# A change to a kernel

A Trainium2 kernel in raw Bass. Each change is traced through the code before it is run; then its result is given, and at the end why.

## The inputs

From the reference program:

~~~python
D_MODEL = 2048
BATCH = 1
SEQ = 512
DEPTH = 1
GRID_W = 64
CTX_LEN = 256
EPS = 1e-6
N_MOD = 6
M_HEADS = 4
M_HEAD_DIM = 256
M_WIDTH = M_HEADS * M_HEAD_DIM
M_CHUNK = 64
M_GATES = 4 * M_HEADS
M_COLS = 4 * M_WIDTH + M_GATES
CV_WIDTH = D_MODEL - M_WIDTH
CV_KSIZE = 31
CV_COLS = 2 * CV_WIDTH
D_MIX = M_WIDTH + CV_WIDTH
N_COLS = M_COLS + CV_COLS
PEER_HEADS = 8
PEER_NKEYS = 128
PEER_EXPERTS = PEER_NKEYS * PEER_NKEYS
PEER_QDIM = 256
PEER_HALF = PEER_QDIM // 2
PEER_TOPK = 16
PEER_BLOCK = 128
kernel_name = 'hybrid_mlstm_conformer_peer_dit'
_drawn_inputs = setup_inputs
def setup_inputs(seed: int = 0) -> dict:
    key = jax.random.key(seed)
    ks = jax.random.split(key, 24)
    D = D_MODEL
    def nrm(k, shape, s):
        return jax.random.normal(k, shape, jnp.float32) * s
    gate_base = jnp.concatenate([jnp.zeros((M_HEADS,), jnp.float32), jnp.linspace(3.0, 6.0, M_HEADS, dtype=jnp.float32),
                                 jnp.zeros((M_HEADS,), jnp.float32), jnp.linspace(3.0, 6.0, M_HEADS, dtype=jnp.float32)])
    return {
        'x': nrm(ks[0], (BATCH, SEQ, D), 1.0),
        'c': nrm(ks[1], (BATCH, D), 1.0),
        'ctx': nrm(ks[2], (BATCH, CTX_LEN, D), 1.0),
        'c_ctx': nrm(ks[3], (D,), 1.0),
        'w_mod': nrm(ks[4], (DEPTH, D, N_MOD * D), 0.5 * D ** -0.5),
        'b_mod': nrm(ks[5], (DEPTH, N_MOD * D), 0.02),
        'g_mix': 1.0 + nrm(ks[6], (DEPTH, D), 0.02),
        'g_ffn': 1.0 + nrm(ks[7], (DEPTH, D), 0.02),
        'w_in': nrm(ks[8], (DEPTH, D, N_COLS), D ** -0.5),
        'b_gate': gate_base + nrm(ks[9], (DEPTH, M_GATES), 0.1),
        'g_mhn': 1.0 + nrm(ks[10], (DEPTH, M_WIDTH), 0.02),
        'conv_w': nrm(ks[11], (DEPTH, CV_KSIZE, CV_WIDTH), CV_KSIZE ** -0.5),
        'conv_b': nrm(ks[12], (DEPTH, CV_WIDTH), 0.02),
        'cn_g': 1.0 + nrm(ks[13], (DEPTH, CV_WIDTH), 0.02),
        'cn_b': nrm(ks[14], (DEPTH, CV_WIDTH), 0.02),
        'w_out': nrm(ks[15], (DEPTH, D_MIX, D), D_MIX ** -0.5),
        'w_query': nrm(ks[16], (DEPTH, D, PEER_HEADS * PEER_QDIM), D ** -0.5),
        'sub_keys': nrm(ks[17], (DEPTH, 2, PEER_NKEYS, PEER_HALF), PEER_HALF ** -0.5),
        'u_emb': nrm(ks[18], (DEPTH, PEER_EXPERTS, D), D ** -0.5),
        'v_emb': nrm(ks[19], (DEPTH, PEER_EXPERTS, D), 1.0),
        'g_final': 1.0 + nrm(ks[20], (D,), 0.02),
    }
def setup_inputs(seed=0):
    import zlib
    import numpy as np
    out = dict(_drawn_inputs(seed))
    spreads = {}
    factors = {'g_mix': 3.34,
     'g_mhn': 67.899,
     'conv_b': 4.159,
     'cn_g': 56.284,
     'cn_b': 60.404,
     'g_final': 23.435,
     'g_ffn': 11.752}
    for name, (base, spread) in spreads.items():
        noise = np.random.default_rng([zlib.crc32(name.encode()), seed]).standard_normal(out[name].shape)
        drawn = base * np.exp(spread * noise) if base else spread * noise
        out[name] = __import__('jax').numpy.asarray(drawn.astype(out[name].dtype))
    for name, factor in factors.items():
        out[name] = (out[name] * factor).astype(out[name].dtype)
    return out
~~~

## The kernel

This version passes the check below. Parts that the changes do not touch are left out, as marked.

~~~python
import concourse.bass as bass
from concourse import mybir
from contextlib import ExitStack
F32 = mybir.dt.float32
F32R = mybir.dt.float32r
BF16 = mybir.dt.bfloat16
U32 = mybir.dt.uint32
ALU = mybir.AluOpType
ACT = mybir.ActivationFunctionType
AX = mybir.AxisListType
P = 128
D = 2048
KT = D // P
T = 512
# ... lines 15 to 17 left out
NB = 512
QT = KT // 4
GRID_W, ROWS = 64, T // 64
EPS = 1e-6
HEADS, HD = 4, 256
MW = HEADS * HD
# ... lines 24 to 26 left out
CW = D - MW
# ... lines 28 to 37 left out
JD = LT - 1
TD = JD * P
CHUNKS = TD // CHUNK
GROUP = 4
GROUPS = NK // GROUP
PRE = 44
# ... lines 44 to 53 stand in the diff
def row_used(n):
    return n + 1 + max(0, n // 8 - 1)
def ring_place(r):
    if r < WO_R:
        return r % 3, MOD1 + r // 3 - (2 if r % 3 == 0 else 1)
    return (r - WO_R) % 4, WO[(r - WO_R) % 4] + (r - WO_R) // 4
# ... lines 60 to 69 stand in the diff
def hybrid_layer(nc, x, c, ctx_in, c_ctx, w_mod, b_mod, g_mix, g_ffn, w_in, w_gate, b_gate, g_mhn, conv_w, conv_b,
                 cn_g, cn_b, w_out, w_query, keys_t, u_t, u_rows, v_t, v_rows, g_final, out):
    mod_dram = nc.dram_tensor("mod_rows", [4 * D], F32)
    part_dram = nc.dram_tensor("mod_row_parts", [4, 4 * D], F32)
# ... lines 74 to 76 left out
    v_dram = nc.dram_tensor("v", [P, 6, HEADS, HD], F32)
# ... lines 78 to 80 left out
    with ExitStack() as ctx:
# ... lines 82 to 86 left out
        mean_w = region("mean_w", P)[:, :]
# ... lines 88 to 98 left out
        with ExitStack() as mixer:
            low = region("low", 28696, mixer)
            top = region("top", 12312, mixer)
            conv_col = region("conv_col", CTILES * TAPS, mixer)[:, :]
            chan_col = region("chan_col", 32, mixer)[:, :]
            c_silu = region("c_silu", 32, mixer)[:, :]
# ... lines 105 to 109 left out
            row_place = region("m_rows", T, mixer)[:, :]
            col_place = region("gate_cols", 10 * 64, mixer)[:, :]
# ... lines 112 to 153 left out
        with ExitStack() as sweep:
            acc = region("acc", JD * D, sweep)[:, :].rearrange("p (j n) -> p j n", j=JD)
# ... lines 156 to 163 left out
        ring = R0.rearrange("p (q k n) -> p q k n", q=4, n=NB)
# ... lines 165 to 196 left out
        v_aug = low[:, 8192:14360].rearrange("p (s h e) -> p s h e", s=6, h=HEADS)
        probT = low[:, 14360:20504].rearrange("p (d s t) -> p d s t", d=2, t=T)
        row_buf_c = low[:, 21528:22552].rearrange("p (b n) -> p b n", b=2)
        kT = low[:, 22552:28696].rearrange("p (f t) -> p f t", t=L)
        oT = top[:, 0:4096].rearrange("p (f t) -> p f t", t=T)
        h_sum = top[:, 8216:12312].rearrange("p (j h e) -> p j h e", j=LT, h=HEADS)
        m_rows = row_place[0:64, :]
        g_col = col_place[:, 0:384].rearrange("p (s r) -> p s r", r=64)
# ... lines 205 to 210 stand in the diff
        square2_out = top[:, 10264:10264 + T]
        h2_sparse = top[:, 10264:12312]
        rstd_diag = tiny[:, 2240:2752].rearrange("p (i t) -> p i t", i=LT)
# ... lines 214 to 222 left out
        ga2_part = [small[:, i * NB:(i + 1) * NB] for i in range(3)] + [ga2_last]
# ... lines 224 to 239 left out
        bank = ctx.enter_context(nc.psum_tensor("bank", [P, 8, 512], F32))
# ... lines 241 to 249 left out
        quarter_full = [sem(f"quarter_full{q}") for q in range(4)]
# ... lines 251 to 264 left out
        spill_stored = sem("spill_stored")
        ln_squared = sem("ln_squared")
        ln_std_made = sem("ln_std_made")
        gate_nat = sem("gate_nat")
# ... lines 269 to 271 left out
        qk_loaded = [sem(f"qk_loaded{h}") for h in range(HEADS)]
        row_full = [sem(f"row_full{h}") for h in range(2)]
        row_added = sem("row_added")
        row_taken = sem("row_taken")
        row_meaned = sem("row_meaned")
        v_loaded = [sem(f"v_loaded{h}") for h in range(HEADS)]
# ... lines 278 to 314 left out
        mrow_made = sem("mrow_made")
        mrow_stored = [sem(f"mrow_stored{b}") for b in range(2)]
# ... lines 317 to 386 left out
        def split_hi(act, r):
            if r < FIRST:
                act.wait_ge(first_full[r % 2], 16 * (r // 2 + 1))
            else:
                at, loads = ring_place(r)
                act.wait_ge(quarter_full[at], 16 * (loads + 1))
            if r >= 2:
                act.wait_ge(quarter_used, weights_used(r - 2))
            nc.scalar.activation(weight_slot(r).bitcast(F32R), weight_words(r), ACT.Copy).then_inc(whi_made, 1)
# ... lines 396 to 401 left out
        def _(sp):
            def part(w, b, q):
                return w[b, q, :, :].rearrange("p (k n) -> p k n", n=NB)
            def load(at, src):
                sp.dma_start(ring[:, at, :, :], src).then_inc(quarter_full[at], 16)
# ... lines 407 to 433 left out
            def in_load(r):
                weight_load(r, part(w_in, r // 4, r % 4))
            def row_halves(r):
                b, q = r // 4, r % 4
                for h in range(2):
                    if r == 0:
                        sp.wait_ge(quarter_used, row_used(31))
                    else:
                        sp.wait_ge(row_added, 4 * (r - 1) + 2 * (h + 1))
                    sp.dma_start(ring[:, 3, 2 * h:2 * h + 2, :],
                                 part(w_mod, 8 + b, q)[:, 2 * h:2 * h + 2, :])\
                      .then_inc(row_full[h], 16)
            in_load(4)
# ... lines 447 to 449 left out
            in_load(5)
            in_load(6)
            row_halves(0)
# ... lines 453 to 470 stand in the diff
                sp.dma_start(qT[:, 2 * h:2 * h + 2, :], q_dram[:, 2 * h:2 * h + 2, :]).then_inc(qk_loaded[h], 16)
                sp.dma_start(kT[:, 2 * h:2 * h + 2, :], k_dram[:, 2 * h:2 * h + 2, :]).then_inc(qk_loaded[h], 16)
# ... lines 473 to 488 stand in the diff
                for q in range(4):
                    weight_load(WO_R + 4 * b + q, part(w_out, b, (q + 2) % 4))
            for r in range(U0):
# ... lines 492 to 495 left out
                else:
                    sp.wait_ge(split_made, 2 * (r - 3))
                    sp.dma_start(ring[:, q, :, :], part(w_query, b, q)).then_inc(quarter_full[q], 16)
            with sp.Fori(0, NK // 4) as i:
                for q in range(4):
                    sp.wait_ge(split_made, i * 8 + 2 * (U0 + q - 3))
                    sp.dma_start(ring[:, q, :, :].rearrange("p k n -> p (k n)"),
                                 u_t[bass.ds(i * 4 + q, 1), :, :].rearrange("a p n -> p (a n)"))\
                      .then_inc(quarter_full[q], 16)
            def v_load(unit, group, q):
                sp.wait_ge(split_made, unit * 2 + 2 * (V0 - 3))
                sp.dma_start(ring[:, q, :, :].rearrange("p k n -> p (k n)"),
                             v_t[bass.ds(group, 1), q, :, :].rearrange("g p n -> p (g n)"))\
                  .then_inc(quarter_full[q], 16)
# ... lines 510 to 547 left out
            for j in range(JD):
                for h in range(2):
                    at = slice(h * 1024, (h + 1) * 1024)
                    sp.wait_ge(y_made, 2 * j + h + 2)
                    sp.dma_start(out[0, j * P:(j + 1) * P, at], acc[:, j, at]).then_inc(out_stored, 16)
            sp.wait_ge(out_stored, 16 * (1 + 2 * JD))
        @block.gpsimd
        def _(pool):
            nc.gpsimd.memset(ident, 0.0).then_inc(consts_made, 1)
            nc.gpsimd.memset(mask, 0.0).then_inc(consts_made, 1)
            nc.gpsimd.memset(mean_w, 1.0 / CW).then_inc(consts_made, 1)
# ... lines 559 to 569 left out
            def glu_product(half, c, dst):
                nc.gpsimd.tensor_tensor(out=dst, in0=glu[:, 0, c, :].rearrange("p (r w) -> p r w", w=GRID_W),
                                        in1=glu[:, 1, c, :].rearrange("p (r w) -> p r w", w=GRID_W),
                                        op=ALU.mult).then_inc(glu_used, 1)
            for r in range(WO_R):
# ... lines 575 to 580 left out
                if r == 8:
                    pool.wait_ge(tr_free, 4 * (LT + CT))
                    nc.gpsimd.memset(top[:, 0:4 * UPW], 0.0).then_inc(consts_made, 1)
# ... lines 584 to 608 left out
            for h in range(HEADS):
                pool.wait_ge(s_copied, 6 * (h + 1))
                for s in range(6):
                    hi = T if s >= LT else (s + 1) * P
                    pool.wait_ge(w_made, 12 * h + 6 + s + 1)
                    nc.gpsimd.tensor_tensor(probT[:, 1, s, 0:hi], probT[:, 1, s, 0:hi], scoreT[:, s, 0:hi],
                                            op=ALU.mult).then_inc(p_back_made, 1)
# ... lines 616 to 620 left out
                for f in range(4 * n, 4 * n + 4):
                    conv_rest(f)
                split_lo(pool, WO_R + n)
# ... lines 624 to 631 stand in the diff
            pool.dma_start(row_parts[32:64], part_dram[:, 2 * D:].rearrange("j (r n) -> r j n", n=P))\
                .then_inc(parts_loaded, 16)
# ... lines 634 to 679 left out
        def _(act):
# ... lines 681 to 702 left out
            def transposed(i, g):
                n = 4 * i + g
                act.wait_ge(tr_full, n + 1)
                nc.scalar.activation(xT[:, 4 * g:4 * g + 4, i * P:(i + 1) * P],
                                     bank[:, g if i < LT else (n - 4 * LT) % 3, :].rearrange("p (k t) -> p k t", k=4),
                                     ACT.Copy).then_inc(tr_free, 1)
            def rows_copied(i):
                act.wait_ge(quarter_used, row_used(4 * i + 3))
                nc.scalar.activation(row_buf_a[:, i % 2, :], bank[:, 4 + i % 2, :], ACT.Copy).then_inc(row_copied, 1)
            def token_hi(k):
                act.wait_ge(modulated1, k + 1)
                nc.scalar.activation(hT_hi[:, k, 0:T].bitcast(F32R), xT[:, k, 0:T], ACT.Copy).then_inc(h_hi, 1)
            def context_hi(k):
                act.wait_ge(modulated1, KT + k + 1)
                nc.scalar.activation(hT_hi[:, k, T:L].bitcast(F32R), xT[:, k, T:L], ACT.Copy).then_inc(h_hi, 1)
# ... lines 718 to 738 left out
            act.dma_start(gate_b, b_gate[0, :].unsqueeze(1)).then_inc(rows_loaded, 16)
            def take_rows(b):
                act.wait_ge(row_added, 16 * (b + 1))
                if b >= 4:
                    act.wait_ge(mrow_stored[0], 16)
                nc.scalar.activation(row_acc[b % 4], bank[:, 3 + 4 * (b % 2), :], ACT.Copy).then_inc(row_taken, 1)
            def store_rows(g):
                act.wait_ge(row_meaned, g + 1)
                nc.scalar.activation(row_place, bank[:, 2 + 4 * g, :], ACT.Copy, scale=float(CW)).then_inc(mrow_made, 1)
# ... lines 748 to 759 stand in the diff
                if e:
                    act.wait_ge(spill_stored, 16 * e)
            def empty_set(j):
                s = 4 * (j % 2)
                src = bank[:, s:s + 4, :]
                if j < 4:
                    if j == 2:
                        act.wait_ge(glu_used, 4)
                    nc.scalar.activation(glu[:, j % 2, :, :], src, ACT.Sigmoid if j % 2 else ACT.Copy)\
# ... lines 769 to 774 left out
                if j < 6:
                    nc.scalar.activation(buf, src, ACT.Copy, scale=HD ** -0.5).then_inc(set_free, 1)
# ... lines 777 to 780 left out
                act.dma_start(dst[:, 4 * (j % 2):4 * (j % 2) + 4, :], buf).then_inc(spill_stored, 16)
            for j in range(PAIRED):
                for q in range(4):
# ... lines 784 to 798 left out
                            take_rows(j - 1)
                    if q == 3:
# ... lines 801 to 806 stand in the diff
                    if n >= 2:
                        dst, src = spill_v[:, b, :], bank[:, b, :]
# ... lines 809 to 813 left out
                    nc.scalar.activation(dst, src, ACT.Copy).then_inc(kv_free, 1)
                act.wait_ge(kv_free, 6 * (n + 1))
                if n < 2:
                    act.dma_start(k_dram[:, 4 * n:4 * n + 4, :], spill_k[n]).then_inc(spill_stored, 16)
                else:
                    act.dma_start(v_dram[:, :, 2 * n - 4:2 * n - 2, :].rearrange("p s h e -> p s (h e)"), spill_v)\
                       .then_inc(spill_stored, 16)
            def gate_steps(step):
                if step == 0:
# ... lines 823 to 825 left out
                    nc.scalar.activation(gates_in[:, C:L], bank[0:GATES, 6, :], ACT.Identity, bias=gate_b)\
                        .then_inc(gate_nat, 1)
                    nc.scalar.activation(gates_in[:, 0:C], bank[0:GATES, 7, 0:C], ACT.Identity, bias=gate_b)\
                        .then_inc(gate_nat, 1)
                    act.wait_ge(gate_nat, 2)
# ... lines 831 to 835 left out
                elif step == 1:
# ... lines 837 to 847 left out
                    nc.scalar.activation(grow[3], grow[2], ACT.Exp, scale=-1.0).then_inc(gate_act, 1)
                    act.wait_ge(gate_act, 2)
                    nc.scalar.activation(grow[4], grow[3], ACT.Ln, bias=one_col[0:64, :]).then_inc(gate_act, 1)
                elif step == 2:
                    act.wait_ge(gate_dve, 5)
                    nc.scalar.activation(grow[1], grow[2], ACT.Exp, scale=-1.0).then_inc(gate_act, 1)
            for n in range(4):
                for q in range(4):
# ... lines 856 to 871 left out
                    if n == 3 and q == 0:
                        act.wait_ge(ln_scaled, 8)
                        for f in range(CTILES):
                            nc.scalar.activation(convT[:, f, :], convT[:, f, :], ACT.Silu,
                                                 bias=chan_col[:, 8 + f:9 + f], scale=chan_col[:, f:f + 1])\
# ... lines 877 to 882 stand in the diff
            nc.scalar.activation(e_col, bank[:, 7, 0:256].rearrange("p (s r) -> p s r", r=64), ACT.Copy)\
                .then_inc(set_free, 1)
            for h in range(HEADS):
                for s in range(6):
# ... lines 887 to 890 left out
                    nc.scalar.activation(scoreT[:, s, :], bank[:, s % 2, :], ACT.Copy).then_inc(s_copied, 1)
                for d in range(2):
# ... lines 893 to 896 left out
                    for s in range(6):
                        g = g_col[:, s, r:r + 1]
                        if s >= LT:
                            last = nc.scalar.activation(probT[:, d, s, :], bank[:, 2 + d, :], ACT.Exp, bias=g,
                                                        scale=-1.0)
                        else:
                            lo, hi = ((s + 1) * P, T) if d == 0 else (0, s * P)
                            if hi > lo:
                                nc.scalar.activation(probT[:, d, s, lo:hi], bank[:, 2 + d, lo:hi], ACT.Exp, bias=g,
                                                     scale=-1.0)
# ... lines 907 to 914 stand in the diff
                                     ring[:, q, :, :].rearrange("p k n -> p (k n)")[:, at], ACT.Copy)\
                    .then_inc(hi_made, 1)
            act.wait_ge(conv_done, 8)
            for f in range(CTILES):
                nc.scalar.activation(mix_hi[:, 8 + f, :].bitcast(F32R), convT[:, f, :], ACT.Copy)\
                    .then_inc(conv_hi, 1)
            act.wait_ge(p_made, 6 * HEADS)
            act.wait_ge(p_back_made, 6 * HEADS)
# ... lines 923 to 925 left out
            nc.scalar.activation(hrms, hssq, ACT.Sqrt, bias=eps_col, scale=1.0 / HD).then_inc(h_rms, 1)
            act.wait_ge(quarter_used, weights_used(WO_R))
            split_hi(act, WO_R + 2)
            for f in range(8):
                act.wait_ge(ht_mixed, f + 1)
                nc.scalar.activation(mix_hi[:, f, :].bitcast(F32R), oT[:, f, :], ACT.Copy).then_inc(ht_hi, 1)
# ... lines 932 to 949 left out
            act.wait_ge(quarter_full[0], landed[0] + 16)
# ... lines 951 to 953 left out
            for j in range(LT):
                square2(j, 3, 24 + 2 * j + 2)
                act.wait_ge(x2_squared, 12 + j + 1)
                nc.scalar.activation(rms2[:, j:j + 1], hssq[:, 4 * j + 3:4 * j + 4], ACT.Sqrt, bias=ssq2[:, j:j + 1],
                                     scale=1.0 / D).then_inc(x2_rms, 1)
            def h2_part(k):
                act.wait_ge(tr2_full, k + 1)
                nc.scalar.activation(h2_hi[:, k, :, :].bitcast(F32R),
                                     bank[:, k % 4, :].rearrange("p (j t) -> p j t", j=LT), ACT.Identity,
                                     bias=h2_shift[:, k:k + 1], scale=h2_scale[:, k:k + 1]).then_inc(tr2_hi, 1)
            def copy_query(b):
                s = 4 - 4 * (b % 2)
                nc.scalar.activation(query[:, b % 2, :, :], bank[:, s:s + 4, :], ACT.Copy).then_inc(q_copied, 1)
# ... lines 967 to 975 left out
            def copy_h2():
                act.wait_ge(score_copied, 4)
                nc.scalar.activation(bank_rows[:, D - P:D], iota, ACT.Copy).then_inc(h2s_made, 1)
                nc.scalar.activation(bank_rows[:, 0:D - P], h2_sparse[:, 0:D - P], ACT.Copy).then_inc(h2s_made, 1)
                nc.scalar.activation(h2_last, h2_sparse[:, D - P:D], ACT.Copy).then_inc(h2s_made, 1)
            for k in range(3):
                h2_part(k)
            act.wait_ge(quarter_full[1], landed[1] + 16)
# ... lines 984 to 1105 left out
        def _(dve):
            dve.sem_inc(mod_bank_free, 2)
            dve.wait_ge(csig_made, 1)
            nc.vector.tensor_tensor(c_silu, bank[:, 0, 0:32], c_sig, ALU.mult).then_inc(dve_a, 1)
            dve.wait_ge(dve_a, 1)
            nc.vector.tensor_copy(c_rep.rearrange("p k (v r) -> p k v r", v=2),
                                  c_silu.rearrange("p (v k) -> p k v", v=2).unsqueeze(3)
                                  .to_broadcast([P, KT, 2, 16])).then_inc(crep_made, 1)
# ... lines 1114 to 1116 left out
            def normalise(i):
# ... lines 1118 to 1120 left out
                nc.vector.tensor_scalar(x_slot[i], x_slot[i], rstd[:, i:i + 1], None, ALU.mult).then_inc(h_made, 1)
# ... lines 1122 to 1129 left out
            def modulate(k, v, at):
                nc.vector.tensor_scalar(xT[:, k, at], xT[:, k, at], mod_col[:, KT + k, v:v + 1], mod_col[:, k, v:v + 1],
                                        ALU.mult, ALU.add).then_inc(modulated1, 1)
# ... lines 1133 to 1136 left out
            for i in range(8):
# ... lines 1138 to 1146 left out
                scale = mod_col[:, KT + 4 * p:KT + 4 * p + 4, :]
                dve.wait_ge(mod_bank_free, 2 + i + 1)
                nc.vector.scalar_tensor_tensor(scale, scale, 1.0,
                                               mix_col[:, 32 + 4 * p:36 + 4 * p].unsqueeze(2).to_broadcast([P, 4, 2]),
                                               ALU.add, ALU.mult).then_inc(dve_a, 1)
# ... lines 1152 to 1167 left out
            def sum_rows(r):
# ... lines 1169 to 1172 left out
                for kk in range(QT):
                    if kk % 2 == 0:
                        dve.wait_ge(row_full[kk // 2], 16 * (r + 1))
                    factor = c_silu[:, q * QT + kk:q * QT + kk + 1]
                    if q == 0 and kk == 0:
                        nc.vector.tensor_scalar(rows, ring[:, 3, kk, :], factor, None, ALU.mult).then_inc(row_added, 1)
                        continue
# ... lines 1180 to 1185 stand in the diff
                turn_at[n] = t
                n += {20: 2, 31: 3}.get(t, 6 if t < 4 * PAIRED else 14)
            def conv_turn(n):
# ... lines 1189 to 1192 left out
                if t - 5 < 4 * PAIRED:
# ... lines 1194 to 1203 left out
            for pair in range(CTILES // 2):
                dve.wait_ge(glu_done, pair + 1)
                for tap in range(TAPS):
                    for cc in range(2):
# ... lines 1208 to 1213 left out
                        if tap == 0:
                            nc.vector.tensor_scalar(y, u, w, chan_col[:, 16 + f:17 + f], ALU.mult, ALU.add)\
                                .then_inc(conv_step, 1)
                        else:
                            dve.wait_ge(conv_step, n - 1)
                            nc.vector.scalar_tensor_tensor(y, u, w, y, ALU.mult, ALU.add).then_inc(conv_step, 1)
# ... lines 1220 to 1223 left out
                .then_inc(gate_split_made, 1)
            dve.wait_ge(conv_step, 8 * TAPS)
# ... lines 1226 to 1231 stand in the diff
                    .then_inc(ln_step, 1)
# ... lines 1233 to 1238 stand in the diff
            for f in range(CTILES):
                nc.vector.tensor_tensor(convT[:, f, :], convT[:, f, :], ln_inv, ALU.mult)\
# ... lines 1241 to 1246 stand in the diff
            dve.wait_ge(gate_dve, 1)
            nc.vector.tensor_tensor_scan(grow[3], one_col[0:64, :].to_broadcast([64, L]), grow[5], 0.0, ALU.mult,
                                         ALU.add).then_inc(gate_dve, 1)
# ... lines 1250 to 1254 left out
            nc.vector.tensor_tensor(grow[2], grow[3], grow[5], ALU.add).then_inc(gate_dve, 1)
            dve.wait_ge(gate_act, 4)
            for d in range(2):
                r = slice(32 * d, 32 * d + 32)
# ... lines 1259 to 1266 stand in the diff
                nc.vector.tensor_copy(m_hi.bitcast(F32R), grow[5][r, C:L]).then_inc(gate_dve, 1)
                nc.vector.tensor_copy(g_c, grow[4][r, 0:C])
# ... lines 1269 to 1275 left out
            for r in range(8):
                col = 32 * (r // HEADS) + r % HEADS
                last = nc.vector.tensor_tensor(pick[:, r, :].bitcast(F32R), ident[:, col:col + 1].to_broadcast([P, P]),
# ... lines 1279 to 1291 left out
            def product(h, s):
# ... lines 1293 to 1295 left out
                nc.vector.tensor_tensor(probT[:, 0, s, lo:T], probT[:, 0, s, lo:T], scoreT[:, s, lo:T],
                                        ALU.mult).then_inc(p_made, 1)
# ... lines 1298 to 1306 left out
            dve.wait_ge(set_free, 2 + PAIRED + 2)
# ... lines 1308 to 1310 left out
            for h in range(HEADS):
# ... lines 1312 to 1318 left out
                for d in range(2):
                    for j in range(LT):
# ... lines 1321 to 1336 left out
                        if d == 0:
                            nc.vector.tensor_scalar(hs, nb[:, 0:HD], inverse, None, ALU.mult).then_inc(num_free, 1)
# ... lines 1339 to 1356 left out
            for j in range(1, 4):
                nc.vector.tensor_tensor(row_parts[32:64, 0, :], row_parts[32:64, 0, :], row_parts[32:64, j, :], ALU.add)\
                    .then_inc(rows_summed, 1)
                dve.wait_ge(rows_summed, j)
            nc.vector.tensor_tensor(bias_rows, bias_rows, row_parts[:, 0, :], ALU.add).then_inc(rows_summed, 1)
# ... lines 1362 to 1364 left out
                    .then_inc(ht_lo, 1)
            for f in range(8):
# ... lines 1367 to 1374 stand in the diff
                    mixed_rest(f - 1)
            mixed_rest(7)
            dve.wait_ge(cols_full, 1)
            nc.vector.scalar_tensor_tensor(h2_scale, bank[:, 7, 32:48], 1.0, ffn_col, ALU.add, ALU.mult)
# ... lines 1379 to 1381 left out
            def gate_out(b, j):
                nc.vector.tensor_tensor(bank[:, 4 * (b % 2) + j, :], bank[:, 4 * (b % 2) + j, :],
                                        ga1_row[:, b * NB:(b + 1) * NB], ALU.mult).then_inc(wo_step, 1)
            def add_out(b, j):
                part = x2[:, j, b * NB:(b + 1) * NB]
                nc.vector.tensor_tensor(part, part, bank[:, 4 * (b % 2) + j, :], ALU.add).then_inc(wo_step, 1)
# ... lines 1388 to 1404 left out
            nc.vector.tensor_scalar(ssq2, ssq2, 1.0 / D, EPS, ALU.mult, ALU.add).then_inc(a2_made, 1)
# ... lines 1406 to 1424 left out
            for k in range(KT):
# ... lines 1426 to 1432 left out
                if k == 4:
                    nc.vector.scalar_tensor_tensor(h2_sparse, x2[:, LT - 1, :], rstd2[:, LT - 1:LT], sc2_row,
                                                   ALU.mult, ALU.mult).then_inc(a2_made, 1)
                if k == 6:
                    dve.wait_ge(a2_made, 8)
                    nc.vector.tensor_tensor(h2_sparse, h2_sparse, sh2_row, ALU.add).then_inc(h2_made, 1)
# ... lines 1439 to 1688 left out
        def _(pe):
            mm = nc.tensor.matmul
# ... lines 1691 to 1747 left out
            for n in range(32):
                i, q = n // 4, n % 4
                pe.wait_ge(quarter_full[q], 16 * (i + 1))
# ... lines 1751 to 1758 left out
                if n >= 8 and n % 8 in (2, 4, 6, 7) and not (n == 30 or n == 31):
                    first_piece(n // 8 - 1, (2, 4, 6, 7).index(n % 8))
# ... lines 1761 to 1763 left out
            first_piece(2, 3)
            for kk in range(QT):
# ... lines 1766 to 1777 stand in the diff
                par = j % 2
                pe.wait_ge(set_free, j + 1)
                for q in range(4):
                    r = 4 * j + q
                    pe.wait_ge(wsplit_made, r + 1)
                    for kk in range(QT):
                        k = q * QT + kk
# ... lines 1785 to 1789 left out
                        for m in range(4):
                            if k == 0 and j == 6 and m == 2:
                                pe.wait_ge(mrow_made, 1)
# ... lines 1793 to 1806 left out
            def kv_block(n):
                for q in range(4):
                    r = KV_R + 4 * n + q
                    pe.wait_ge(wsplit_made, r + 1)
                    for kk in range(QT):
                        k = q * QT + kk
                        seen = []
                        def first_use(b):
# ... lines 1815 to 1817 left out
                            if n:
                                pe.wait_ge(kv_free, 6 * (n - 1) + BANK_ORDER.index(b) + 1)
                            elif b >= 4:
                                pe.wait_ge(set_free, 2 + PAIRED)
                            elif b == 3:
                                pe.wait_ge(row_taken, PAIRED - 1)
                        if n < 2:
                            for m in range(4):
# ... lines 1826 to 1828 left out
                                if r > KV_R:
                                    last = context_part(r, kk, m, first_use)
                        else:
                            for b in BANK_ORDER:
                                first_use(b)
                                last = mm3(bank[:, b, :], h_parts(k, slice(b * P, (b + 1) * P)),
                                           weight_parts(r, kk, slice(0, NB)), k == 0, k == KT - 1)
                    if r == KV_R:
                        pe.wait_ge(set_free, 2 + PAIRED)
                        for kk in range(QT):
# ... lines 1839 to 1844 stand in the diff
                        pe.wait_ge(mrow_made, 2)
                        norm_pass(1, ln_tile_sum)
                    if r == KV_R + 10:
                        norm_pass(CTILES + 2, ln_square_sum)
            def norm_pass(count, tile_sum):
                pe.wait_ge(ln_step, count)
                mm(bank[:, 6, :], mean_w, tile_sum, start=True, stop=True).then_inc(pass_full, 1)
# ... lines 1852 to 1862 left out
            kv_block(3)
            pe.wait_ge(gate_dve, 9)
# ... lines 1865 to 1879 stand in the diff
                    if h:
                        pe.wait_ge(w_made, 12 * h)
                    mm(bank[:, 2 + d, :], pick[:, HEADS * d + h, :].bitcast(F32R), m_split.bitcast(F32R), start=True,
                       stop=True).then_inc(m_full, 1)
                pe.wait_ge(qk_loaded[h], 32)
                for s in range(6):
# ... lines 1886 to 1888 left out
                    for k in range(2):
                        last = mm(bank[:, s % 2, :], kT[:, 2 * h + k, s * P:(s + 1) * P], qT[:, 2 * h + k, :],
# ... lines 1891 to 1910 stand in the diff
                        n = 8 * h + 4 * d + j
                        keys = [4, 5] + [s for s in range(LT) if (s <= j if d == 0 else s >= j)]
                        if n >= 2:
                            pe.wait_ge(num_free, n - 1)
                        for i, s in enumerate(keys):
# ... lines 1916 to 1923 stand in the diff
                def product(kk, j):
                    k = (q + 2) % 4 * QT + kk
                    at = slice(j * P, (j + 1) * P)
                    return mm3(bank[:, 4 * (b % 2) + j, :], [mix_hi[:, k, at], mix_lo[:, k, at]],
                               weight_parts(r, kk, slice(0, NB)), q == 0 and kk == 0, q == 3 and kk == 3)
                if r == WO_R + 15:
                    for j in range(LT):
                        for kk in range(QT):
# ... lines 1932 to 1934 left out
                for kk in range(QT):
# ... lines 1936 to 1943 left out
            pe.wait_ge(conv_lo, 4)
            mix_unit(WO_R)
# ... lines 1946 to 1952 stand in the diff
                if f >= 4:
                    pe.wait_ge(ht_mixed, f - 3)
# ... lines 1955 to 2123 left out
~~~

## The check

Each version is built for the chip and then run in the instruction-level simulator with its race detector on. The run must end, and the outputs must be finite and agree with the reference within bounds. A version can fail by a data race, a semaphore race, a deadlock, NaN or inf, wrong values, a read of memory that it has not written, or a refusal by the build. The simulator fills memory that was never written with NaN and refuses most reads of bytes that still belong to an earlier tile.

## Change 1, to the kernel above

~~~diff
--- before.py
+++ after.py
@@ -44,10 +44,11 @@
 CHUNK_UNITS = 12
 GROUPS_AT = (0, 0, 2, 1, 2, 1, 2, 2, 1, 2, 1, 2)
 PAIRED, KV_R, WO_R = 8, 32, 48
+SUMMED = 12
 FIRST = 4
 MOD1 = 8
 MOD2 = (22, 23, 23, 8)
-WO = tuple(n + 8 for n in MOD2)
+WO = tuple(n + 16 - SUMMED for n in MOD2)
 WQ = tuple(n + 4 for n in WO)
 def mod_block(i):
     return i // 2 + 4 * (i % 2)
@@ -60,10 +61,10 @@
 def weights_used(r):
     if r < 2:
         return row_used(8 * r + 15) + 1
-    return 32 + r + 1 if r < WO_R else 32 + WO_R + 32 + r - WO_R + 1
+    return 32 + r + 1 if r < WO_R else 32 + WO_R + 4 * (16 - SUMMED) + r - WO_R + 1
 ROW_ORDER = (0, 1, 3, 2)
 def rows_used_up(b, q):
-    return 32 + WO_R + 4 * (b - PAIRED) + ROW_ORDER.index(q) + 1
+    return 32 + WO_R + 4 * (b - SUMMED) + ROW_ORDER.index(q) + 1
 BANK_ORDER = (0, 4, 1, 2, 5, 3)
 CONV_TURN = 10
 CONV_LAST = 40
@@ -205,6 +206,8 @@
         e_col = col_place[:, 384:640].rearrange("p (s r) -> p s r", r=64)
         row_parts = m_rows.rearrange("p (j n) -> p j n", j=4)
         row_acc = [row_place, row_buf_b[:, 0, :], row_buf_b[:, 1, :], col_place[:, 0:NB]]
+        late_acc = [row_place, col_place[:, 0:NB], top[:, 0:NB], top[:, NB:2 * NB]]
+        late_out = top[:, 2 * NB:3 * NB]
         x2 = low[:, 8192:16384].rearrange("p (j n) -> p j n", j=LT)
         g_ffn_row, ga1_row = top[:, 4072:6120], top[:, 6120:8168]
         sc2_row, sh2_row = tiny[:, 0:2048], top[:, 8216:10264]
@@ -453,18 +456,24 @@
             for r in range(1, 4 * PAIRED):
                 row_halves(r)
                 in_load(r + 6)
-            for r in range(4 * PAIRED + 6, WO_R):
-                in_load(r)
+            late, weight = 4 * PAIRED, 4 * PAIRED + 6
+            for halves, weights in ((1, 4), (1, 1), (1, 2), (4, 1), (3, 1), (3, 1), (3, 0)):
+                for _ in range(halves):
+                    row_halves(late)
+                    late += 1
+                for _ in range(weights):
+                    in_load(weight)
+                    weight += 1
             def row_load(b, q):
-                if b > PAIRED:
+                if b > SUMMED:
                     sp.wait_ge(quarter_used, rows_used_up(b - 1, q))
                 elif q < 3:
                     sp.wait_ge(quarter_used, weights_used(WO_R - 3 + q))
                 else:
-                    sp.wait_ge(row_added, 16 * PAIRED)
+                    sp.wait_ge(row_added, 16 * SUMMED)
                 load(q, part(w_mod, 8 + b, q))
             for q in ROW_ORDER[0:3]:
-                row_load(8, q)
+                row_load(SUMMED, q)
             sp.wait_ge(quarter_used, weights_used(WO_R - 1))
             sp.wait_ge(spill_stored, 16 * 6)
             def qk_load(h):
@@ -473,16 +482,21 @@
             def v_load_head(h):
                 sp.dma_start(v_aug[:, :, h, 0:HD], v_dram[:, :, h, :]).then_inc(v_loaded[h], 16)
             qk_load(0)
-            row_load(8, ROW_ORDER[3])
-            for b in range(9, 16):
-                for q in ROW_ORDER:
-                    row_load(b, q)
-                if b in (9, 10, 12):
-                    qk_load((9, 10, 12).index(b) + 1)
-                if b == 9:
-                    sp.wait_ge(spill_stored, 16 * 8)
-                if b in (9, 10, 12, 14):
-                    v_load_head((9, 10, 12, 14).index(b))
+            row_load(12, ROW_ORDER[3])
+            qk_load(1)
+            for q in ROW_ORDER:
+                row_load(13, q)
+            sp.wait_ge(spill_stored, 16 * 8)
+            v_load_head(0)
+            qk_load(2)
+            for q in ROW_ORDER:
+                row_load(14, q)
+            v_load_head(1)
+            qk_load(3)
+            v_load_head(2)
+            v_load_head(3)
+            for q in ROW_ORDER:
+                row_load(15, q)
             sp.wait_ge(gate_dve, 9)
             sp.dma_start(oT, o_dram[:, :, :]).then_inc(o_loaded, 16)
             for b in range(4):
@@ -624,8 +638,8 @@
             for j in range(LT):
                 pool.wait_ge(num_full, 8 * LT)
                 pool.dma_start(x2[:, j, :], x[0, j * P:(j + 1) * P, :]).then_inc(x2_loaded, 16)
-            pool.wait_ge(mrow_stored[0], 16 * 5)
-            pool.wait_ge(mrow_stored[1], 16 * 5)
+            pool.wait_ge(mrow_stored[0], 16 * 4)
+            pool.wait_ge(mrow_stored[1], 16 * 3)
             pool.wait_ge(m_full, 2 * HEADS)
             pool.dma_start(row_parts[0:32, 0, :], part_dram[0, 0:2 * D].rearrange("(r n) -> r n", n=P))\
                 .then_inc(parts_loaded, 16)
@@ -748,12 +762,19 @@
                 act.wait_ge(mrow_made, g + 1)
                 act.dma_start(part_dram[0, 4 * g * NB:4 * (g + 1) * NB].rearrange("(b n) -> b n", b=4),
                               row_place[0:P:32, :]).then_inc(mrow_stored[g], 16)
+            def store_late():
+                act.wait_ge(row_meaned, 3)
+                act.wait_ge(spill_stored, 16 * 7)
+                nc.scalar.activation(late_out, bank[:, 7, :], ACT.Copy, scale=float(CW) / 4).then_inc(mrow_made, 1)
+                act.wait_ge(mrow_made, 3)
+                act.dma_start(part_dram[:, PAIRED * NB:SUMMED * NB].rearrange("j (b n) -> b j n", b=4),
+                              late_out[0:P:32, :].unsqueeze(1).to_broadcast([4, 4, NB])).then_inc(mrow_stored[0], 16)
             def copy_row(b, n, buf):
                 act.wait_ge(quarter_used, rows_used_up(b, ROW_ORDER[3]))
-                if b >= 10:
-                    act.wait_ge(mrow_stored[b % 2], 16 * (b // 2 - 3))
+                if b >= 14:
+                    act.wait_ge(mrow_stored[b % 2], (16 * 3, 16 * 2)[b % 2])
                 nc.scalar.activation(buf[:, b % 2, :], bank[:, n, :], ACT.Copy).then_inc(mrow_made, 1)
-                act.wait_ge(mrow_made, 2 + b - 7)
+                act.wait_ge(mrow_made, b - 8)
                 act.dma_start(part_dram[:, b * NB:(b + 1) * NB], buf[0:P:32, b % 2, :])\
                    .then_inc(mrow_stored[b % 2], 16)
             def spilled(e):
@@ -801,6 +822,8 @@
                         empty_set(j)
             def empty_kv(n):
                 spilled(4 + n)
+                if n == 3:
+                    act.wait_ge(mrow_stored[0], 16 * 2)
                 if n == 1:
                     act.wait_ge(conv_step, 8 * TAPS)
                 for b in BANK_ORDER:
@@ -877,6 +900,8 @@
                                 .then_inc(conv_done, 1)
                     if n == 3 and q < 3:
                         gate_steps(q)
+                        if q == 2:
+                            store_late()
             act.wait_ge(pass_full, 4)
             nc.scalar.activation(g_col, bank[:, 6, 0:384].rearrange("p (s r) -> p s r", r=64), ACT.Copy)\
                 .then_inc(set_free, 1)
@@ -907,8 +932,8 @@
                             last = nc.scalar.activation(probT[:, d, s, s * P:(s + 1) * P], diag_arg[:, d, s, :],
                                                         ACT.Exp, scale=-1.0)
                         last.then_inc(w_made, 1)
-                for b in (8 + 2 * h, 9 + 2 * h):
-                    copy_row(b, 4 if b == 8 else 6 + b % 2, row_buf_c)
+                for b in ((12, 13), (14,), (), (15,))[h]:
+                    copy_row(b, 4 if b == 12 else 6 + b % 2, row_buf_c)
             def hi_half(q, h):
                 at = slice(h * 1024, (h + 1) * 1024)
                 nc.scalar.activation(split[:, q % 2, 0, at].bitcast(F32R),
@@ -1180,6 +1205,19 @@
                     dve.wait_ge(row_added, 4 * r + kk)
                     nc.vector.scalar_tensor_tensor(rows, ring[:, 3, kk, :], factor, rows, ALU.mult, ALU.add)\
                         .then_inc(row_added, 1)
+            def sum_late(r):
+                b, q = r // 4, r % 4
+                acc = late_acc[b - PAIRED]
+                for kk in range(QT):
+                    if kk % 2 == 0:
+                        dve.wait_ge(row_full[kk // 2], 16 * (r + 1))
+                    factor = c_silu[:, q * QT + kk:q * QT + kk + 1]
+                    if q == 0 and kk == 0:
+                        nc.vector.tensor_scalar(acc, ring[:, 3, kk, :], factor, None, ALU.mult).then_inc(row_added, 1)
+                        continue
+                    dve.wait_ge(row_added, 4 * r + kk)
+                    nc.vector.scalar_tensor_tensor(acc, ring[:, 3, kk, :], factor, acc, ALU.mult, ALU.add)\
+                        .then_inc(row_added, 1)
             turn_at = {}
             n = 0
             for t in range(CONV_TURN, WO_R):
@@ -1226,6 +1264,9 @@
             dve.wait_ge(row_meaned, 2)
             nc.vector.tensor_reduce(ln_tile_sum, convT.rearrange("p f t -> p t f"), AX.X, ALU.add)\
                 .then_inc(ln_step, 1)
+            dve.wait_ge(mrow_stored[1], 16)
+            for r in range(32, 34):
+                sum_late(r)
             dve.wait_ge(pass_full, 1)
             for f in range(CTILES):
                 nc.vector.tensor_tensor(convT[:, f, :], convT[:, f, :], bank[:, 6, :], ALU.subtract)\
@@ -1233,6 +1274,8 @@
             dve.wait_ge(ln_squared, 1)
             nc.vector.tensor_reduce(ln_square_sum, ln_sq.rearrange("p f t -> p t f"), AX.X, ALU.add)\
                 .then_inc(ln_step, 1)
+            for r in range(34, 38):
+                sum_late(r)
             dve.wait_ge(ln_std_made, 1)
             nc.vector.reciprocal(ln_inv, ln_std).then_inc(ln_rstd, 1)
             dve.wait_ge(ln_rstd, 1)
@@ -1241,6 +1284,10 @@
                     .then_inc(ln_scaled, 1)
             for kind in range(2):
                 nc.vector.memset(grow[2 + kind], 0.0).then_inc(gate_clear, 1)
+            for r in range(38, 48):
+                if r == 40:
+                    dve.wait_ge(spill_stored, 16 * 7)
+                sum_late(r)
             dve.wait_ge(gate_act, 3)
             nc.vector.scalar_tensor_tensor(grow[5], grow[1], 0.0, grow[4], ALU.min, ALU.subtract)\
                 .then_inc(gate_dve, 1)
@@ -1259,8 +1306,7 @@
                 g_c, g_x = g_nat[r, 0:C], g_nat[r, C:L]
                 m_hi, m_lo, e_x = m_split[r, :], m_split[64 + 32 * d:96 + 32 * d, :], e_nat[r, :]
                 if d == 0:
-                    dve.wait_ge(mrow_stored[0], 16)
-                    dve.wait_ge(mrow_stored[1], 16)
+                    dve.wait_ge(row_meaned, 3)
                 if d:
                     g_c, g_x, e_x = g_c[:, ::-1], g_x[:, ::-1], e_x[:, ::-1]
                     m_hi, m_lo = m_hi[:, ::-1], m_lo[:, ::-1]
@@ -1367,8 +1413,8 @@
                 dve.wait_ge(ht_full, f + 1)
                 if f == 0:
                     dve.wait_ge(o_loaded, 16)
-                    dve.wait_ge(mrow_stored[0], 16 * 5)
-                    dve.wait_ge(mrow_stored[1], 16 * 5)
+                    dve.wait_ge(mrow_stored[0], 16 * 4)
+                    dve.wait_ge(mrow_stored[1], 16 * 3)
                 nc.vector.scalar_tensor_tensor(oT[:, f, :], bank[:, 4 + f % 4, :], chan_col[:, 24 + f:25 + f],
                                                oT[:, f, :], ALU.mult, ALU.mult).then_inc(ht_mixed, 1)
                 if f:
@@ -1766,12 +1812,19 @@
                 first_piece(3, kk)
             pe.wait_ge(mod_bank_free, 2 + 8)
             def row_unit(b, q, n):
-                pe.wait_ge(quarter_full[q], 16 * (MOD2[q] + b - PAIRED + 1))
+                pe.wait_ge(quarter_full[q], 16 * (MOD2[q] + b - SUMMED + 1))
                 row_quarter(n, q, q, ROW_ORDER[3])
             def mean_rows(g):
                 pe.wait_ge(row_taken, 4 * (g + 1))
                 for b in range(4):
                     last = mm(bank[32 * b:32 * b + 32, 2 + 4 * g, :], mean_w[:, 0:32], row_acc[b], start=True, stop=True,
+                              tile_position=(0, 32 * b))
+                last.then_inc(row_meaned, 1)
+            def mean_late():
+                pe.wait_ge(row_added, 16 * SUMMED)
+                pe.wait_ge(gate_nat, 2)
+                for b in range(4):
+                    last = mm(bank[32 * b:32 * b + 32, 7, :], mean_w[:, 0:32], late_acc[b], start=True, stop=True,
                               tile_position=(0, 32 * b))
                 last.then_inc(row_meaned, 1)
             for j in range(1, PAIRED):
@@ -1839,6 +1892,8 @@
                             for m in range(4):
                                 last = context_part(r, kk, m)
                     last.then_inc(quarter_used, 1)
+                    if r == KV_R + 14:
+                        mean_late()
                     if r == KV_R + 4:
                         mean_rows(1)
                     if r == KV_R + 8:
@@ -1865,15 +1920,16 @@
             for s in range(6):
                 at = C + s * P if s < LT else (s - LT) * P
                 nc.tensor.transpose(bank[:, 6, 64 * s:64 * s + 64], g_nat[:, at:at + P], ident[0:64, 0:64])
+            pe.wait_ge(mrow_made, 3)
             for s in range(LT):
                 last = nc.tensor.transpose(bank[:, 7, 64 * s:64 * s + 64], e_nat[:, s * P:(s + 1) * P],
                                            ident[0:64, 0:64])
             last.then_inc(pass_full, 1)
             pe.wait_ge(kv_free, 18 + BANK_ORDER.index(4) + 1)
-            def row_block(b):
-                if b >= 10:
-                    pe.wait_ge(mrow_made, b - 7)
-                for q in ROW_ORDER:
+            def row_block(b, order=ROW_ORDER):
+                if b >= 14:
+                    pe.wait_ge(mrow_made, b - 10)
+                for q in order:
                     row_unit(b, q, 6 + b % 2)
             def head_scores(h):
                 for d in range(2):
@@ -1891,20 +1947,23 @@
                                   start=k == 0, stop=k == 1)
                     last.then_inc(s_full, 1)
             for q in ROW_ORDER[0:3]:
-                row_unit(8, q, 4)
+                row_unit(12, q, 4)
             pe.wait_ge(kv_free, 24)
             pe.wait_ge(pick_made, 2)
             head_scores(0)
-            row_unit(8, ROW_ORDER[3], 4)
+            row_unit(12, ROW_ORDER[3], 4)
             pe.wait_ge(set_free, 2 + PAIRED + 2)
-            row_block(9)
+            row_block(13, ROW_ORDER[0:3])
             for h in range(HEADS):
                 if h + 1 < HEADS:
                     head_scores(h + 1)
-                    row_block(10 + 2 * h)
+                if h == 0:
+                    row_block(13, ROW_ORDER[3:])
+                if h == 1:
+                    row_block(14)
                 pe.wait_ge(v_loaded[h], 16)
                 if h == 0:
-                    pe.wait_ge(mrow_made, 3)
+                    pe.wait_ge(mrow_made, 4)
                 for d in range(2):
                     pe.wait_ge((p_made, p_back_made)[d], 6 * (h + 1))
                     for j in range(LT):
@@ -1916,8 +1975,8 @@
                             last = mm(bank[:, 4 + n % 2, 0:HD + 1], probT[:, d, s, j * P:(j + 1) * P],
                                       v_aug[:, s, h, :], start=i == 0, stop=i == len(keys) - 1)
                         last.then_inc(num_full, 1)
-                if h + 1 < HEADS:
-                    row_block(11 + 2 * h)
+                if h == 2:
+                    row_block(15)
             def mix_unit(r):
                 b, q = (r - WO_R) // 4, (r - WO_R) % 4
                 pe.wait_ge(wsplit_made, r + 1)
@@ -1946,7 +2005,7 @@
             pe.wait_ge(conv_lo, 8)
             mix_unit(WO_R + 1)
             pe.wait_ge(num_free, 32)
-            pe.wait_ge(mrow_made, 10)
+            pe.wait_ge(mrow_made, 7)
             for f in range(8):
                 h, e = f // 2, f % 2
                 pe.wait_ge(h_normed, 4 * (h + 1))
~~~

### Trace

1. The diff, in order.
- Constants: `SUMMED = 12`; `WO`, `weights_used` and `rows_used_up` rebased.
- New views `late_acc` (row_place, col_place, top[0:1024]) and `late_out` (top[1024:1536]).
- SP: 16 more `row_halves` interleaved with `in_load(38..47)`; row blocks 12..15 replace 8..15; q/k/v loads reordered.
- Pool: `mrow_stored` totals 5/5 become 4/3.
- ACT: `store_late` (bank 7, mrow_made, mrow_stored[0]), new `copy_row` counts, a wait in `empty_kv(3)`, copies regrouped per head.
- DVE: `sum_late(32..47)`; gate wait becomes row_meaned 3; final waits 4/3.
- PE: `mean_late` in bank 7, a bank-7 wait, row blocks rescheduled around the heads, mrow_made counts.

2. Constants. Four row blocks remain, so quarters 0..3 each take 4 row loads: `n + 16 - SUMMED` = n + 4. `weights_used(48)` = 32 + 48 + 16 + 1 = 97, and the row units raise quarter_used from 80 to 96. `rows_used_up(12, 2)` = 84, `rows_used_up(13, 2)` = 88, `rows_used_up(15, 2)` = 96. These agree.

3. SP interleave. Halves 1+1+1+4+3+3+3 = 16 (rows 32..47); weights 4+1+2+1+1+1+0 = 10 (38..47). Weights below WO_R go to `r % 3`, so ring slot 3 belongs to the rows alone. Could a weight be stuck behind a row? Weight 45 follows row 38, whose first half waits for row_added 150 and its second for 152, needing row 37's sum, which follows `ln_square_sum`. PE's `norm_pass(CTILES + 2, ...)` after r = 42 needs ln_step 10 too, and `split_hi(45)` waits for r = 43 to be used, so ACT reaches `ln_squared` before that split. Weight 46 follows row 41, needing row 40's sum and spill_stored 112. ACT's `split_hi(46)` needs r = 44 used, which needs `kv_free` from `empty_kv(2)`, so that spill is issued earlier on ACT. No cycle appears here.

4. Late sums. `late_acc[0]` is row_place: DVE waits for `mrow_stored[1], 16`, so the second row store has left it. `late_acc[1]` was a `mean_rows(1)` operand, closed by the DVE wait for row_meaned 2. `late_acc[2]` and `[3]` start at r = 40, after `spill_stored, 16 * 7`; `empty_kv(3)` waits for mrow_stored[0] 32 before reusing the spill area. The layout lines of that area are left out, so nothing more is claimed about it.

5. `mean_late`. It waits for row_added 192 = 48 * 4 and gate_nat 2, so ACT has read bank 7. ACT copies under row_meaned 3 and raises mrow_made to 3; PE's bank 7 transposes wait for that. Value: the mean weights divide by CW, `scale=float(CW) / 4` leaves a quarter, and the DMA writes it to four parts which DVE adds: the full sum. The destination "b j n" is [4, 4, 512] and the source [4, 1, 512] broadcast to the same shape. Could ACT's `gate_steps(2)` hang before it? It needs gate_dve 5, after sum 47 on DVE; rows 45..47 wait only for SP's earlier loads and DVE's own sums. That closes.

6. `copy_row` counts. mrow_made: 2 early, 3 late, then b = 12 gives 4, 13 gives 5, 14 gives 6, 15 gives 7: `b - 8` is right, as is PE's 7 after `mix_unit(WO_R + 1)`. mrow_stored[0]: early, late, 12, 14 = 4; mrow_stored[1]: early, 13, 15 = 3. Block 14 waits for 48, block 15 for 32; both match the buffer's previous user. PE's `b - 10` gives 4 for block 14 and 5 for block 15, the latter freeing bank 7 of block 13.

7. Order of heads, ACT against PE. ACT for head 0: six copies `scoreT[:, s, :]` from `bank[:, s % 2, :]`, the exponentials, then `copy_row(12)` and `copy_row(13)` from `((12, 13), (14,), (), (15,))[h]`. Only then come the six score copies of head 1.

PE: three quarters of block 12, `head_scores(0)`, the last quarter of 12, `row_block(13, ROW_ORDER[0:3])`, then loop h = 0: `head_scores(1)`, and after it `row_block(13, ROW_ORDER[3:])`.

quarter_used runs 80, 84 after block 12, 87 after three quarters of 13, and 88 only after the last. `copy_row(13)` waits for `rows_used_up(13, 2)` = 88.

Question: can PE finish `head_scores(1)` while ACT stands in `copy_row(13)`? It writes six score tiles into two banks: s = 0 and 2 to bank 0, s = 1 and 3 to bank 1. Tiles 0 and 1 can go, because ACT has copied head 0. Tile 2 may overwrite bank 0 only after ACT has copied tile 0 of head 1, that is s_copied 7. ACT has made only 6, and its seventh copy sits behind `copy_row(13)`.

8. Testing that cycle. The three lines 1886 to 1888 in PE's s loop, where the wait on the bank would stand, are left out. Printed code still forces the need: two banks, six tiles, an ACT reader per tile. Without a wait on that copy, PE would overwrite a tile that ACT had not read. The Trainium skill's PSUM page makes concurrent access by two engines to one bank and quadrant an error, and its architecture page says engines synchronise only through semaphores. The passing version must hold PE there.

In the old order all of block 9 was issued before the loop, so ACT's copies of 8 and 9 after head 0 never depended on `head_scores(1)`. Blocks 10 and 11 were copied after ACT's head 1, when PE could proceed. The new order breaks that for block 13.

So PE waits for s_copied 7, ACT waits for quarter_used 88, and each is behind the other in its own in-order stream. SP's load of that quarter cannot help, since PE never reaches the unit.

9. Remaining places. Block 14 repeats the pattern: ACT copies it after head 1, PE issues it after `head_scores(2)`. Block 15 is issued by PE at h = 2 and copied after head 3, which is sound. The wait for mrow_made 4 at h = 0 would be met by `copy_row(12)`, but PE stops before it.

10. Weighing. The constants, late sums and their banks hold on the printed lines. The cycle between ACT's `copy_row(13)` and PE's `head_scores(1)` is fixed by program order and does not depend on timing. The forecast is a hang in the first heads; only the unseen wait leaves doubt, and its absence would give a bank race instead.

Verdict before the run: it deadlocks (chance of passing: 5 in 100).

### Result

The version deadlocked.

~~~text
DeadlockException: Deadlock detected!
simulate(): machine quiescent with 53 timeline(s) still parked — deadlock:
  core 0 I-14697: parked on SemWait { wait: SyncWait { sync_type: semaphore, id: 175, ant_name: Some("s_copied"), wait_mode: sem_ge_imm, wait_value: Some(7), wait_reg: None }, receive_overhead_ns: 29 }
  core 0 I-3630: parked on SemWait { wait: SyncWait { sync_type: semaphore, id: 113, ant_name: Some("quarter_used"), wait_mode: sem_ge_imm, wait_value: Some(88), wait_reg: None }, receive_overhead_ns: 8 }
  core 0 I-439: parked on SemWait { wait: SyncWait { sync_type: semaphore, id: 113, ant_name: Some("quarter_used"), wait_mode: sem_ge_imm, wait_value: Some(88), wait_reg: None }, receive_overhead_ns: 0 }
[cut]
~~~

## Trying a fix

Step 7 found this: I-14697 is PE parked on s_copied 7, and the quarter_used 88 wait is that of ACT's `copy_row(13)`; the rest is cut. With ACT's `copy_row(13)` left after head 0, block 13 must finish before `head_scores(1)`. Step 9's block 14 has the same slip before `head_scores(2)`.

~~~diff
--- before.py
+++ after.py
@@ -1954,11 +1954,9 @@
             row_unit(12, ROW_ORDER[3], 4)
             pe.wait_ge(set_free, 2 + PAIRED + 2)
-            row_block(13, ROW_ORDER[0:3])
+            row_block(13)
             for h in range(HEADS):
                 if h + 1 < HEADS:
                     head_scores(h + 1)
                 if h == 0:
-                    row_block(13, ROW_ORDER[3:])
-                if h == 1:
                     row_block(14)
                 pe.wait_ge(v_loaded[h], 16)
~~~

Block 13 now reaches quarter_used 88 before the loop, and block 14 reaches 92 before `head_scores(2)`, so neither ACT copy stands behind scores that wait for it. SP's loads need only 84 and 88 by then, and `spill_stored` 128 comes before ACT's heads. Counts, banks and buffers stay. The risk is a race in left-out overlaps, from the earlier q, k and v loads or the late sums, which the deadlock may have hidden. Chance of passing: 83 in 100.

The patched version passed the check.

The message prints two waits for quarter_used 88 and names no engine. By the printed code one is that of ACT's `copy_row(13)`, and the other is SP's before `row_load(14, 2)`, which is held up by the cycle and is no part of it. The run confirms the patched order in the simulator (it was not run on a chip): the cycle is cured, with no wait added and the late sums kept. Given up are the placing of block 13's last quarter after `head_scores(1)` and of block 14 after `head_scores(2)`. By the printed order block 14 could also stand after head 0's numerators, still before `head_scores(2)`, where block 11 stood before the change; that was not run. Its move was not tested alone, so that it was needed rests on the code.

## Why change 1 failed

The deciding rule comes from the code: each engine runs its stream in order, so the increment that a wait needs may not stand behind a step that needs work placed after that wait. Before the change, issuing all of block 9 ahead of the loop protected these lines. The Trainium skill's page on debugging hangs lists unsatisfiable semaphore waits as a cause of hangs, so a chip would be expected to hang too; that was not run.

The trace in hindsight. The forecast of a hang in the first heads was right. Steps 7 and 8 decided it, and both hold.

Step 8 inferred PE's wait from the printed code, since the lines where it would stand are left out; the message prints it, which settles the doubt in step 10 about a bank race instead. Step 3's "ACT reaches `ln_squared` before that split" also rested on left-out lines; the patched version keeps those loads and sums and passes.

Step 9's second cycle follows from the failing order, but the run stopped before it. The patched version removes both cycles together, so no run shows the second one by itself.

To carry over. When a change moves a producer's units behind a step that needs the consumer's next copies, replay both in-order streams together with semaphore counts, checking that each consumer wait is met by units issued before any producer step that needs an increment which the consumer makes only after that wait.
